# A change to a kernel

A Trainium2 kernel in raw Bass. Each change is traced through the code before it is run; then its result is given, and at the end why.

## The inputs

From the reference program:

~~~python
D_MODEL = 2048
BATCH = 1
SEQ = 256
DEPTH = 1
F32 = jnp.float32
CHUNK = 64
N_META = 16
N_MIXERS = 3
CONV_WIDTH = 31
MLA_HEADS = D_MODEL // 128
MLA_Q_LORA = D_MODEL // 4
MLA_KV_LORA = D_MODEL // 8
MLA_NOPE = 128
MLA_ROPE = 64
MLA_V = 128
ROPE_THETA = 10000.0
Q_BLOCK = 128
HGRN_HEAD_DIM = 128
HGRN_HEADS = D_MODEL // HGRN_HEAD_DIM
HGRN_BLOCK = 16
N_EXPERTS = 32
N_GROUPS = 4
EXPERTS_PER_GROUP = N_EXPERTS // N_GROUPS
TOP_K = 2
EXPERT_FF = D_MODEL // 4
MOE_BLOCK = 256
DEEPNORM_ALPHA = (2 * DEPTH) ** 0.25
DEEPNORM_BETA = (8 * DEPTH) ** -0.25
N_CONV_LAYERS = len(range(0, DEPTH, N_MIXERS))
N_MLA_LAYERS = len(range(1, DEPTH, N_MIXERS))
N_HGRN_LAYERS = len(range(2, DEPTH, N_MIXERS))
LN_EPS = 1e-5
RMS_EPS = 1e-6
kernel_name = 'hybrid_chunk_causal_conv_mla_hgrn2_moe'
~~~

The reference program's inputs, by name, type and shape:

~~~text
x: float32 [1, 256, 2048]
meta_tokens: float32 [16, 2048]
ln_mix_g: float32 [1, 2048]
ln_mix_b: float32 [1, 2048]
ln_ffn_g: float32 [1, 2048]
ln_ffn_b: float32 [1, 2048]
conv_pw1_w: float32 [1, 2048, 4096]
conv_pw1_b: float32 [1, 4096]
conv_dw_w: float32 [1, 31, 2048]
conv_dw_b: float32 [1, 2048]
conv_ln_g: float32 [1, 2048]
conv_ln_b: float32 [1, 2048]
conv_pw2_w: float32 [1, 2048, 2048]
conv_pw2_b: float32 [1, 2048]
mla_wdq: float32 [0, 2048, 512]
mla_q_norm_g: float32 [0, 512]
mla_wuq: float32 [0, 512, 3072]
mla_wdkv: float32 [0, 2048, 320]
mla_kv_norm_g: float32 [0, 256]
mla_wukv: float32 [0, 256, 4096]
mla_wo: float32 [0, 2048, 2048]
hgrn_w_in: float32 [0, 2048, 8192]
hgrn_lb_logits: float32 [1, 2048]
hgrn_norm_g: float32 [0, 128]
hgrn_wo: float32 [0, 2048, 2048]
router_w: float32 [2048, 32]
router_b: float32 [32]
moe_w_gate: float32 [1, 32, 2048, 512]
moe_w_up: float32 [1, 32, 2048, 512]
moe_w_down: float32 [1, 32, 512, 2048]
~~~

## The kernel

This version passes the check below. Parts that the changes do not touch are left out, as marked.

~~~python
import concourse.bass as bass
from concourse import mybir
from concourse.bass import ds
from contextlib import ExitStack
D = 2048
SEQ = 256
META = 16
LEN = META + SEQ
TAPS = 31
E = 32
GROUPS = 4
PER = E // GROUPS
FF = 512
P = 128
KT = D // P
TT = SEQ // P
SLOTS = 64
BLOCKS = SEQ // SLOTS
ALPHA = 2.0 ** 0.25
LN_EPS = 1e-5
PAD = TAPS - 1 - META
PAR = 5 + TAPS
RING = 12
CONV_SLOTS = 8
BIG = 4096.0
LOOKUPS = BLOCKS + 1
N_CONSTS = 11
TAP_OPS = 1 + 4 + 4 * TAPS
def build(nc, xT_in, x_in, par_in, w1, w2, b2, ln1_g, ln1_b, ln2_g, ln2_b, rw_in, rb_in, wg, wu, wd, out):
    f32, u32, i32 = mybir.dt.float32, mybir.dt.uint32, mybir.dt.int32
    ALU, ACT, AX = mybir.AluOpType, mybir.ActivationFunctionType, mybir.AxisListType
    ctx = ExitStack()
    with ctx:
        def sb(name, shape, dt=f32):
            return ctx.enter_context(nc.sbuf_tensor(name, shape, dt))
        def sem(name):
            return ctx.enter_context(nc.semaphore(name))
        h_rows = nc.dram_tensor("h_rows", (SEQ * 2, D // 2), f32, kind="Internal").ap()
        y_rows = nc.dram_tensor("y_rows", (SEQ * 2 * 2, D // 2), f32, kind="Internal").ap()
        ring = sb("ring", [P, RING, 2048])
        xT = sb("xT", [P, KT, LEN])
        squares = xT[:, :, 0:SEQ]
        hT = xT[:, :, 0:SEQ]
        conv = sb("conv", [P, KT, SEQ])
# ... lines 45 to 57 left out
        ident = sb("ident", [P, P])
        before = sb("before", [P, P])
# ... lines 60 to 62 left out
        mv = sb("mv", [P, TT, 2])
        rstd = sb("rstd", [P, TT])
# ... lines 65 to 76 left out
        hot = sb("hot", [P, 2, TT, E])
        gates = sb("gates", [P, 2, TT])
        gsum = sb("gsum", [P, TT])
        picked = sb("picked", [P, E])
        routed = sb("routed", [P, TT, E])
        rank = sb("rank", [P, TT, E])
        rows = sb("rows", [P, TT, E, 2])
        token2 = sb("token2", [P, TT])
        expert_no = sb("expert_no", [P, E])
        most = sb("most", [P, 1])
        more = sb("more", [P, BLOCKS])
        pairs_f = sb("pairs_f", [P, 1])
        pairs_i = sb("pairs_i", [P, 1], i32)
        slot_no = sb("slot_no", [P, LOOKUPS, 2, SLOTS])
        half_off = sb("half_off", [P, 1])
        pick = sb("pick", [P, 2, TT, P])
        g_at = [sb(f"g_at{q}", [P, 1], u32) for q in range(2)]
        s_at = [sb(f"s_at{q}", [P, 1], u32) for q in range(2)]
        xg = [sb(f"xg{q}", [P, 1024]) for q in range(2)]
        xgT = [conv[:, 4 * q:4 * q + 4, :].rearrange("p k (a c) -> p (k a) c", c=P) for q in range(2)]
        y = [conv[:, 8 + 4 * q:12 + 4 * q, :].rearrange("p k c -> p (k c)") for q in range(2)]
        act_sb, mid = acc[:, 0, :], acc[:, 1, :]
        midT = acc[:, 2, :].rearrange("p (c s) -> p c s", c=2)
        ps = ctx.enter_context(nc.psum_tensor("ps", [P, 8, 512], f32))
        ps_g, ps_u, ps_mid, ps_idx = ps[:, 0, 0:256], ps[:, 1, 0:256], ps[:, 2, 0:256], ps[:, 3, 0:2]
        ps_xT, ps_y = ps[:, 4:6, :], ps[:, 6:8, :]
        arrived = [sem(f"arrived{s}") for s in range(RING)]
        freed = [sem(f"freed{s}") for s in range(RING)]
        xT_in_s = [sem("xT_lo"), sem("xT_hi")]
        par_s, x_s, b2_s, gain_s, bias_s, rw_s, rb_s = (
            sem(n) for n in ("par_in", "x_in", "b2_in", "gain_in", "bias_in", "rw_in", "rb_in"))
        consts = sem("consts")
# ... lines 109 to 120 left out
        root1 = sem("root1")
        var1 = sem("var1")
        h_ready = sem("h_ready")
        h_stored = sem("h_stored")
        hT_ps = sem("hT_ps")
        hT_sb = sem("hT_sb")
        logits = sem("logits")
        scores_s = sem("scores")
        routed_s = sem("routed_s")
        ranks_ps = sem("ranks_ps")
        pairs_s = sem("pairs_s")
        alpha_h = sem("alpha_h")
        picked_s = sem("picked_s")
        idx_ps = sem("idx_ps")
        idx_sb = sem("idx_sb")
        gather_turn, scatter_turn = sem("gather_turn"), sem("scatter_turn")
        gathered = [sem(f"gathered{q}") for q in range(2)]
        scattered = [sem(f"scattered{q}") for q in range(2)]
        xT_ps = sem("xT_ps")
        xT_sb = sem("xT_sb")
        act_done = sem("act_done")
        mid_done = sem("mid_done")
        midT_ps = sem("midT_ps")
        midT_sb = sem("midT_sb")
# ... lines 145 to 148 left out
        var2, root2 = sem("var2"), sem("root2")
# ... lines 150 to 152 left out
        def wait(eng, s, value):
            if isinstance(value, int) and value <= 0:
                return
            eng.wait_ge(s, value)
# ... lines 157 to 160 left out
        CHUNKS = []
# ... lines 162 to 164 left out
        CHUNKS += [("down", f, 0) for f in range(4)]
        def slot_of(j):
            return (CONV_SLOTS + j) % RING
        def used_before(s):
            return 8 * 4 // CONV_SLOTS + KT // CONV_SLOTS if s < CONV_SLOTS else 0
        def chunk_used(eng, j, items):
            if not (isinstance(items, int) and items <= 0):
                eng.wait_ge(freed[slot_of(j)], used_before(slot_of(j)) + items)
        GATE_END, UP_END, DOWN_END = 6, 7, 11
        def expert_of(m):
            return m % E
        def block_of(m):
            return m // E
        def item_loop(eng, body, more_pairs):
            body(0)
            with eng.Fori(1, E // 2) as i:
                body(i)
            with eng.If(more_pairs > E // 2):
                with eng.Fori(E // 2, more_pairs) as i:
                    body(i)
        def load_pairs(eng):
            eng.wait_ge(pairs_s, 1)
            return eng.value_load(pairs_i[0:1, 0:1], min_val=E // 2, max_val=BLOCKS * E // 2)
        @block.sync
        def _(sp):
            def pw1_chunks(i):
                for q in range(2):
                    for c in range(4):
                        s = 4 * q + c
                        col = (c // 2) * D + (2 * i + q) * 256
                        wait(sp, freed[s], i)
                        k0 = 8 * (c % 2)
                        sp.dma_start(ring[:, s, :].rearrange("p (k n) -> p k n", k=8),
                                     w1_v[:, k0:k0 + 8, ds(col, 256)]).then_inc(arrived[s], 16)
# ... lines 199 to 212 left out
            for k in range(KT):
                s = k % CONV_SLOTS
                sp.wait_ge(freed[s], 4 + k // CONV_SLOTS)
                sp.dma_start(ring[:, s, :], w2[k * P:(k + 1) * P, :]).then_inc(arrived[s], 16)
            def expert_chunks(n):
                e = expert_of(n)
                for j, (kind, a, c0) in enumerate(CHUNKS):
                    s = slot_of(j)
                    wait(sp, freed[s], used_before(s) + n)
                    if kind == "down":
                        src = wd_v[ds(e, 1), a, :, :].rearrange("o p n -> (o p) n")
                    else:
                        src = (wg_v if kind == "gate" else wu_v)[ds(e, 1), a, :, c0 * FF:(c0 + 4) * FF]\
                            .rearrange("o p n -> (o p) n")
                    sp.dma_start(ring[:, s, :], src).then_inc(arrived[s], 16)
            def pair(i):
                for q in range(2):
                    expert_chunks(2 * i + q)
# ... lines 231 to 250 left out
        def _(pool):
            n_marks = [0]
            def mark(ins):
                n_marks[0] += 1
                ins.then_inc(marks, 1)
                pool.wait_ge(marks, n_marks[0])
            def const(ins):
                ins.then_inc(consts, 1)
# ... lines 259 to 267 left out
            const(nc.gpsimd.iota(token2[:, :], [[2 * P, TT]], base=0, channel_multiplier=2, **fl))
            const(nc.gpsimd.iota(expert_no[:, :], [[1, E]], base=0, channel_multiplier=0, **fl))
            const(nc.gpsimd.iota(grank[:, :], [[-1, GROUPS]], base=GROUPS, channel_multiplier=0, **fl))
            const(nc.gpsimd.iota(slot_no[:, :, :, :], [[SLOTS, LOOKUPS], [0, 2], [1, SLOTS]], base=0,
                                 channel_multiplier=0, **fl))
            mark(nc.gpsimd.memset(half_off[:, :], BIG + 1.0))
            const(nc.gpsimd.affine_select(out=half_off[:, :], in_=half_off[:, :], compare_op=ALU.is_ge, fill=BIG,
                                          base=-SLOTS, pattern=[[0, 1]], channel_multiplier=1))
            for q in range(2):
                const(nc.gpsimd.memset(xg[q][:, :], 0.0))
            pool.wait_ge(consts, N_CONSTS)
            more_pairs = load_pairs(pool)
            pool.wait_ge(h_stored, 16 * TT)
            last_h, last_y = pool.to_reg(SEQ * 2 - 1), pool.to_reg(SEQ * 4 - 1)
            def gather(m, q):
                pool.wait_ge(idx_sb, m + 1)
                wait(pool, xT_ps, m - 1)
                pool.sem_inc(gather_turn, 1)
                nc.gpsimd.indirect_dma_start(
                    out=xg[q][:, :], out_offset=None, in_=h_rows,
                    in_offset=bass.IndirectOffsetOnAxis(ap=g_at[q][:, 0:1], axis=0),
                    bounds_check=last_h, oob_is_err=False).then_inc(gathered[q], 16)
            def pair(i):
                for q in range(2):
                    n = 2 * i + q
                    gather(n + 1, 1 - q)
                    pool.wait_ge(y_sb[0], n + 1)
                    pool.wait_ge(y_sb[1], n + 1)
                    pool.sem_inc(scatter_turn, 1)
                    nc.gpsimd.indirect_dma_start(
                        out=y_rows, out_offset=bass.IndirectOffsetOnAxis(ap=s_at[q][:, 0:1], axis=0),
                        in_=y[q][:, :], in_offset=None,
                        bounds_check=last_y, oob_is_err=False).then_inc(scattered[q], 16)
            gather(0, 0)
            pair(0)
            with pool.Fori(1, E // 2) as i:
                pair(i)
            for q in range(2):
                pool.wait_ge(scattered[q], 16 * (E // 2))
            pool.wait_ge(gathered[0], 16 * (E // 2 + 1))
            with pool.If(more_pairs > E // 2):
                with pool.Fori(E // 2, more_pairs) as i:
                    pair(i)
                for q in range(2):
                    pool.wait_ge(scattered[q], 16 * more_pairs)
                pool.wait_ge(gathered[0], 16 * more_pairs + 16)
            pool.sem_inc(experts_done, 1)
        @block.scalar
        def _(act):
            act.wait_ge(par_s, 16)
            def gates_of(i):
                for j in range(4):
                    q, c = j // 2, j % 2
                    act.wait_ge(freed[4 * q + 3], i + 1)
                    wait(act, taps, (i - 1) * TAP_OPS + 5)
                    nc.scalar.activation(glu_sig[:, j, :], ps[:, 4 * q + 2 + c, 0:LEN], ACT.Sigmoid,
                                         bias=par[:, ds((4 * i + j) * PAR + 1, 1)]).then_inc(glu_s, 1)
# ... lines 325 to 333 left out
            for k in range(KT):
                act.wait_ge(scaled, k // 4 + 1)
                nc.scalar.activation(conv[:, k, :], conv[:, k, :], ACT.Silu,
                                     scale=par[:, k * PAR + 3:k * PAR + 4],
                                     bias=par[:, k * PAR + 4:k * PAR + 5]).then_inc(silu_c, 1)
            for t in range(TT):
                act.wait_ge(var1, t + 1)
                nc.scalar.activation(rstd[:, t:t + 1], rstd[:, t:t + 1], ACT.Sqrt).then_inc(root1, 1)
            h_store = h_rows.rearrange("(t p g) c -> t p (g c)", t=TT, g=2)
            for t in range(TT):
                act.wait_ge(h_ready, t + 1)
                act.dma_start(h_store[t], h[:, t, :]).then_inc(h_stored, 16)
                act.wait_ge(hT_ps, t + 1)
                nc.scalar.activation(hT[:, 0:8, t * P:(t + 1) * P],
                                     ps[:, 4 * t:4 * t + 2, :].rearrange("p b (k c) -> p (b k) c", c=P),
                                     ACT.Copy).then_inc(hT_sb, 1)
            act.wait_ge(logits, 1)
            nc.scalar.activation(score[:, :, :], ps[:, 0, 0:TT * E].rearrange("p (t e) -> p t e", t=TT),
                                 ACT.Sigmoid).then_inc(scores_s, 1)
            more_pairs = load_pairs(act)
            def evacuate_xT(m, q):
                act.wait_ge(xT_ps, m + 1)
                chunk_used(act, UP_END, m - 1)
                nc.scalar.activation(xgT[q][:, :, :], ps_xT.rearrange("p b (k c) -> p (b k) c", c=P),
                                     ACT.Copy).then_inc(xT_sb, 1)
            def pair(i):
                for q in range(2):
                    n = 2 * i + q
                    chunk_used(act, GATE_END, n + 1)
                    wait(act, mid_done, n)
                    nc.scalar.activation(act_sb, ps_g, ACT.Silu).then_inc(act_done, 1)
                    evacuate_xT(n + 1, 1 - q)
                    chunk_used(act, DOWN_END, n + 1)
                    wait(act, scattered[q], 16 * i)
                    nc.scalar.activation(y[q][:, 0:512], ps_y[:, 0, :], ACT.Copy).then_inc(y_sb[0], 1)
            evacuate_xT(0, 0)
            pair(0)
            with act.Fori(1, E // 2) as i:
                pair(i)
# ... lines 373 to 379 left out
        def _(dve):
            n_step = [0]
            def done(ins):
                n_step[0] += 1
                ins.then_inc(step, 1)
                dve.wait_ge(step, n_step[0])
# ... lines 386 to 427 left out
            dve.wait_ge(sums, 2)
            nc.vector.tensor_scalar(rstd_c[:, :], ps[:, 1, 0:SEQ], LN_EPS, None, ALU.add).then_inc(var_in, 1)
            dve.wait_ge(root, 1)
            done(nc.vector.reciprocal(rstd_c[:, :], rstd_c[:, :]))
            for c in range(4):
                part = conv[:, 4 * c:4 * c + 4, :]
                nc.vector.tensor_tensor(part, part, rstd_c[:, :].rearrange("p (o t) -> p o t", o=1)
                                        .broadcast_to([P, 4, SEQ]), ALU.mult).then_inc(scaled, 1)
            def norm_stats(t, var_s):
                for c in range(4):
                    ins = nc.vector.bn_stats(stats[:, t, c, :], h[:, t, c * 512:(c + 1) * 512])
                done(ins)
                done(nc.vector.bn_aggr(mv[:, t, :], stats[:, t, :, :].rearrange("p c s -> p (c s)")))
                nc.vector.tensor_scalar(rstd[:, t:t + 1], mv[:, t, 1:2], LN_EPS, None, ALU.add).then_inc(var_s, 1)
            def norm_apply(t, root_s, ready):
                dve.wait_ge(root_s, t + 1)
                done(nc.vector.reciprocal(rstd[:, t:t + 1], rstd[:, t:t + 1]))
                done(nc.vector.scalar_tensor_tensor(out=h[:, t, :], in0=h[:, t, :], scalar=mv[:, t, 0:1],
                                                    in1=gain[:, :], op0=ALU.subtract, op1=ALU.mult))
                nc.vector.scalar_tensor_tensor(out=h[:, t, :], in0=h[:, t, :], scalar=rstd[:, t:t + 1],
                                               in1=bias[:, :], op0=ALU.mult, op1=ALU.add).then_inc(ready, 1)
            dve.wait_ge(x_s, 16)
            dve.wait_ge(gain_s, 16)
            dve.wait_ge(bias_s, 16)
            for t in range(TT):
                if t == 0:
                    dve.wait_ge(pw2, 1)
                else:
                    dve.wait_ge(freed[(KT - 1) % CONV_SLOTS], 4 + KT // CONV_SLOTS)
                done(nc.vector.scalar_tensor_tensor(
                    out=h[:, t, :], in0=h[:, t, :], scalar=ALPHA,
                    in1=ps[:, 4 * t:4 * t + 4, :].rearrange("p b n -> p (b n)"), op0=ALU.mult, op1=ALU.add))
                norm_stats(t, var1)
                norm_apply(t, root1, h_ready)
            for t in range(TT):
                dve.wait_ge(hT_ps, t + 1)
# ... lines 464 to 501 left out
                                    ).then_inc(routed_s, 1)
            dve.wait_ge(routed_s, 1)
            t2 = token2[:, :].rearrange("p (t o) -> p t o", o=1).broadcast_to([P, TT, E])
            done(nc.vector.tensor_scalar(rows[:, :, :, 0], t2, -BIG, None, ALU.add))
            done(nc.vector.tensor_tensor(rows[:, :, :, 1], t2, hot[:, 1, :, :], ALU.add))
            done(nc.vector.tensor_scalar(rows[:, :, :, 1], rows[:, :, :, 1], 2.0, -BIG, ALU.mult, ALU.add))
            dve.wait_ge(ranks_ps, 1)
            ps_rank = ps[:, 1, 0:TT * E].rearrange("p (t e) -> p t e", t=TT)
            done(nc.vector.scalar_tensor_tensor(out=rank[:, :, :], in0=ps_rank, scalar=1.0,
# ... lines 511 to 517 left out
            done(ins)
            done(nc.vector.reduce_sum(pairs_f[:, :], more[:, :], AX.X))
            nc.vector.tensor_copy(pairs_i[:, :], pairs_f[:, :]).then_inc(pairs_s, 1)
            def pick_slots(m, q):
                e, b = expert_of(m), block_of(m)
                wait(dve, idx_ps, m - 1)
                nc.vector.tensor_tensor(
                    pick[:, q, :, :],
                    slot_no[:, ds(b, 1), :, :].rearrange("p o g s -> p o (g s)").broadcast_to([P, TT, P]),
                    rank[:, :, ds(e, 1)].broadcast_to([P, TT, P]), ALU.is_equal).then_inc(picked_s, 1)
            def indices(m, q, scatters):
                dve.wait_ge(idx_ps, m + 1)
                wait(dve, scattered[q], 16 * scatters)
                nc.vector.tensor_tensor(g_at[q][:, :], ps_idx[:, 0:1], half_off[:, :], ALU.add)
                nc.vector.tensor_tensor(s_at[q][:, :], ps_idx[:, 1:2], half_off[:, :], ALU.add
                                        ).then_inc(idx_sb, 1)
            pick_slots(0, 0)
            for k in range(2):
                for t in range(TT):
                    nc.vector.tensor_tensor_reduce(out=picked[:, :], in0=score[:, t, :], in1=hot[:, k, t, :],
                                                   scale=1.0, scalar=0.0, op0=ALU.mult, op1=ALU.add,
                                                   accum_out=gates[:, k, t:t + 1]).then_inc(step, 1)
                    n_step[0] += 1
                    dve.wait_ge(step, n_step[0])
            done(nc.vector.tensor_tensor(gsum[:, :], gates[:, 0, :], gates[:, 1, :], ALU.add))
            done(nc.vector.reciprocal(gsum[:, :], gsum[:, :]))
            for k in range(2):
                ins = nc.vector.tensor_tensor(gates[:, k, :], gates[:, k, :], gsum[:, :], ALU.mult)
            done(ins)
            indices(0, 0, 0)
            more_pairs = load_pairs(dve)
            def pair(i):
                for q in range(2):
                    n = 2 * i + q
                    pick_slots(n + 1, 1 - q)
                    indices(n + 1, 1 - q, i + q)
                    dve.wait_ge(act_done, n + 1)
                    chunk_used(dve, UP_END, n + 1)
                    wait(dve, midT_ps, n)
                    nc.vector.tensor_tensor(mid, act_sb, ps_u, ALU.mult).then_inc(mid_done, 1)
                    dve.wait_ge(midT_ps, n + 1)
                    chunk_used(dve, DOWN_END, n)
                    nc.vector.tensor_copy(midT, ps_mid.rearrange("p (c s) -> p c s", c=2)
                                          ).then_inc(midT_sb, 1)
                    chunk_used(dve, DOWN_END, n + 1)
                    wait(dve, scattered[q], 16 * i)
                    nc.vector.tensor_copy(y[q][:, 512:1024], ps_y[:, 1, :]).then_inc(y_sb[1], 1)
            pair(0)
            dve.wait_ge(h_stored, 16 * TT)
            nc.vector.tensor_scalar(h[:, :, :], h[:, :, :], ALPHA, None, ALU.mult).then_inc(alpha_h, 1)
            with dve.Fori(1, E // 2) as i:
                pair(i)
            with dve.If(more_pairs > E // 2):
                with dve.Fori(E // 2, more_pairs) as i:
                    pair(i)
            dve.wait_ge(alpha_h, 1)
            dve.wait_ge(gain2_s, 16)
            dve.wait_ge(bias2_s, 16)
            for t in range(TT):
                dve.wait_ge(y_in[t], 16)
                for k in range(2):
                    done(nc.vector.scalar_tensor_tensor(
                        out=h[:, t, :], in0=ring[:, 2 * t + k, :], scalar=gates[:, k, t:t + 1], in1=h[:, t, :],
                        op0=ALU.mult, op1=ALU.add))
                norm_stats(t, var2)
                norm_apply(t, root2, out_ready)
        @block.tensor
        def _(pe):
            def pw1_pair(i, q):
                wait(pe, glu_s, 4 * (i - 1) + 2 * q + 2)
                wait(pe, taps, (i - 1) * TAP_OPS + 1 + 2 * (q + 1) + 2 * TAPS * q)
                for c in range(4):
                    s = 4 * q + c
# ... lines 591 to 599 left out
            def pw1_pass(i):
                for q in range(2):
                    pw1_pair(i, q)
# ... lines 603 to 655 left out
            nc.tensor.matmul(ps[:, 2, 0:E], ones[:, :], routed[:, 0, :], start=True, stop=False)
            nc.tensor.matmul(ps[:, 2, 0:E], ones[:, :], routed[:, 1, :], start=False, stop=True
                             ).then_inc(ranks_ps, 1)
            def slot_rows(m, q):
                pe.wait_ge(picked_s, m + 1)
                wait(pe, idx_sb, m)
                for t in range(TT):
                    mm = nc.tensor.matmul(ps_idx, pick[:, q, t, :],
                                          rows[:, t, ds(expert_of(m), 1), :].rearrange("p o r -> p (o r)"),
                                          start=(t == 0), stop=(t == TT - 1))
                mm.then_inc(idx_ps, 1)
            def transpose_rows(m, q, gathers):
                pe.wait_ge(gathered[q], 16 * gathers)
                wait(pe, xT_sb, m)
                for c in range(8):
                    mm = nc.tensor.transpose(ps_xT[:, c // 4, (c % 4) * P:(c % 4 + 1) * P],
                                             xg[q][:, c:1024:8], ident[:, :])
                mm.then_inc(xT_ps, 1)
            def chunk_landed(j, n):
                s = slot_of(j)
                pe.wait_ge(arrived[s], 16 * (used_before(s) + n) + 16)
                return s
            def pair(i):
                for q in range(2):
                    n = 2 * i + q
                    pe.wait_ge(xT_sb, n + 1)
                    wait(pe, act_done, n)
                    wait(pe, mid_done, n)
                    for j in range(8):
                        kind, g, c0 = CHUNKS[j]
                        s = chunk_landed(j, n)
                        chunk = ring[:, s, :].rearrange("p (c f) -> p c f", c=4)
                        dst = ps_g if kind == "gate" else ps_u
                        for c in range(4):
                            for hh in range(2):
                                mm = nc.tensor.matmul(dst[hh * SLOTS:(hh + 1) * SLOTS, :],
                                                      xgT[q][:, c0 + c, g * SLOTS:(g + 1) * SLOTS],
                                                      chunk[:, c, hh * 256:(hh + 1) * 256],
                                                      start=(g == 0 and c0 + c == 0),
                                                      stop=(g == 1 and c0 + c == 7))
                        mm.then_inc(freed[s], 1)
                        if j == 1:
                            slot_rows(n + 1, 1 - q)
                    transpose_rows(n + 1, 1 - q, i + q + 1)
                    pe.wait_ge(mid_done, n + 1)
                    wait(pe, midT_sb, n)
                    for c in range(2):
                        mm = nc.tensor.transpose(ps_mid[:, c * P:(c + 1) * P], mid[:, c * P:(c + 1) * P], ident[:, :])
                    mm.then_inc(midT_ps, 1)
                    pe.wait_ge(midT_sb, n + 1)
                    wait(pe, y_sb[0], n)
                    wait(pe, y_sb[1], n)
                    for f in range(4):
                        s = chunk_landed(8 + f, n)
                        for nb in range(2):
                            for g in range(2):
                                mm = nc.tensor.matmul(ps_y[g * SLOTS:(g + 1) * SLOTS, nb, :],
                                                      midT[:, f % 2, (f // 2) * SLOTS:(f // 2 + 1) * SLOTS],
                                                      ring[:, s, g * 1024 + nb * 512:g * 1024 + (nb + 1) * 512],
                                                      start=(f == 0), stop=(f == 3))
                        mm.then_inc(freed[s], 1)
            slot_rows(0, 0)
            transpose_rows(0, 0, 1)
            more_pairs = load_pairs(pe)
            item_loop(pe, pair, more_pairs)
def kernel(**inputs):
    import numpy as np
    import concourse.bacc as bacc
    from concourse import mybir as _mybir
    from concourse.bass_utils import run_bass_kernel_spmd
    inp = {n: np.asarray(a) for n, a in inputs.items()}
    tokens = np.concatenate([inp["meta_tokens"], inp["x"][0]], axis=0)
    tiles = [inp["conv_pw1_b"][0][:D].reshape(KT, P), inp["conv_pw1_b"][0][D:].reshape(KT, P),
             inp["conv_dw_b"][0].reshape(KT, P), inp["conv_ln_g"][0].reshape(KT, P), inp["conv_ln_b"][0].reshape(KT, P)]
    tiles += [tap.reshape(KT, P) for tap in inp["conv_dw_w"][0]]
    par = np.stack(tiles, axis=0).transpose(2, 1, 0).reshape(P, KT * PAR)
    rw = inp["router_w"].reshape(KT, P, E).transpose(1, 0, 2).reshape(P, KT * E)
    arrays = {
        "xT": tokens.T, "x": inp["x"][0], "par": par, "w1": inp["conv_pw1_w"][0], "w2": inp["conv_pw2_w"][0],
        "b2": inp["conv_pw2_b"], "ln1_g": inp["ln_mix_g"], "ln1_b": inp["ln_mix_b"],
        "ln2_g": inp["ln_ffn_g"], "ln2_b": inp["ln_ffn_b"], "rw": rw, "rb": inp["router_b"].reshape(1, E),
        "wg": inp["moe_w_gate"][0], "wu": inp["moe_w_up"][0], "wd": inp["moe_w_down"][0],
    }
    arrays = {f"in_{n}": np.ascontiguousarray(a) for n, a in arrays.items()}
    nc = bacc.Bacc("TRN2", target_bir_lowering=False, num_devices=1)
    args = [nc.dram_tensor(n, a.shape, _mybir.dt.from_np(a.dtype), kind="ExternalInput").ap()
            for n, a in arrays.items()]
    out = nc.dram_tensor("out", (SEQ, D), _mybir.dt.float32, kind="ExternalOutput").ap()
    build(nc, *args, out)
    result = run_bass_kernel_spmd(nc, [arrays], core_ids=[0])
    return result.results[0]["out"].reshape(1, SEQ, D)
~~~

## The check

Each version is built for the chip and then run in the instruction-level simulator with its race detector on. The run must end, and the outputs must be finite and agree with the reference within bounds. A version can fail by a data race, a semaphore race, a deadlock, NaN or inf, wrong values, a read of memory that it has not written, or a refusal by the build. The simulator fills memory that was never written with NaN and refuses most reads of bytes that still belong to an earlier tile.

## Change 1, to the kernel above

~~~diff
--- before.py
+++ after.py
@@ -24,7 +24,7 @@
 CONV_SLOTS = 8
 BIG = 4096.0
 LOOKUPS = BLOCKS + 1
-N_CONSTS = 11
+N_CONSTS = 9
 TAP_OPS = 1 + 4 + 4 * TAPS
 def build(nc, xT_in, x_in, par_in, w1, w2, b2, ln1_g, ln1_b, ln2_g, ln2_b, rw_in, rb_in, wg, wu, wd, out):
     f32, u32, i32 = mybir.dt.float32, mybir.dt.uint32, mybir.dt.int32
@@ -35,7 +35,6 @@
             return ctx.enter_context(nc.sbuf_tensor(name, shape, dt))
         def sem(name):
             return ctx.enter_context(nc.semaphore(name))
-        h_rows = nc.dram_tensor("h_rows", (SEQ * 2, D // 2), f32, kind="Internal").ap()
         y_rows = nc.dram_tensor("y_rows", (SEQ * 2 * 2, D // 2), f32, kind="Internal").ap()
         ring = sb("ring", [P, RING, 2048])
         xT = sb("xT", [P, KT, LEN])
@@ -80,26 +79,24 @@
         picked = sb("picked", [P, E])
         routed = sb("routed", [P, TT, E])
         rank = sb("rank", [P, TT, E])
-        rows = sb("rows", [P, TT, E, 2])
+        rows = sb("rows", [P, TT, E])
         token2 = sb("token2", [P, TT])
         expert_no = sb("expert_no", [P, E])
         most = sb("most", [P, 1])
         more = sb("more", [P, BLOCKS])
         pairs_f = sb("pairs_f", [P, 1])
         pairs_i = sb("pairs_i", [P, 1], i32)
-        slot_no = sb("slot_no", [P, LOOKUPS, 2, SLOTS])
+        slot_no = sb("slot_no", [P, LOOKUPS, SLOTS])
         half_off = sb("half_off", [P, 1])
-        pick = sb("pick", [P, 2, TT, P])
-        g_at = [sb(f"g_at{q}", [P, 1], u32) for q in range(2)]
+        pick = sb("pick", [P, TT, 2, SLOTS])
         s_at = [sb(f"s_at{q}", [P, 1], u32) for q in range(2)]
-        xg = [sb(f"xg{q}", [P, 1024]) for q in range(2)]
-        xgT = [conv[:, 4 * q:4 * q + 4, :].rearrange("p k (a c) -> p (k a) c", c=P) for q in range(2)]
-        y = [conv[:, 8 + 4 * q:12 + 4 * q, :].rearrange("p k c -> p (k c)") for q in range(2)]
+        y = [conv[:, 4 * q:4 * q + 4, :].rearrange("p k c -> p (k c)") for q in range(2)]
+        xgT = conv[:, 8:16, :].rearrange("p k (a i s) -> p (k a) i s", a=2, i=2)
         act_sb, mid = acc[:, 0, :], acc[:, 1, :]
         midT = acc[:, 2, :].rearrange("p (c s) -> p c s", c=2)
         ps = ctx.enter_context(nc.psum_tensor("ps", [P, 8, 512], f32))
-        ps_g, ps_u, ps_mid, ps_idx = ps[:, 0, 0:256], ps[:, 1, 0:256], ps[:, 2, 0:256], ps[:, 3, 0:2]
-        ps_xT, ps_y = ps[:, 4:6, :], ps[:, 6:8, :]
+        ps_gu, ps_mid, ps_idx = ps[:, 0, :], ps[:, 1, 0:256], ps[:, 1, 256:258]
+        ps_y, ps_x = ps[:, 2:4, :], ps[:, 4:8, :]
         arrived = [sem(f"arrived{s}") for s in range(RING)]
         freed = [sem(f"freed{s}") for s in range(RING)]
         xT_in_s = [sem("xT_lo"), sem("xT_hi")]
@@ -121,7 +118,6 @@
         root1 = sem("root1")
         var1 = sem("var1")
         h_ready = sem("h_ready")
-        h_stored = sem("h_stored")
         hT_ps = sem("hT_ps")
         hT_sb = sem("hT_sb")
         logits = sem("logits")
@@ -129,15 +125,13 @@
         routed_s = sem("routed_s")
         ranks_ps = sem("ranks_ps")
         pairs_s = sem("pairs_s")
-        alpha_h = sem("alpha_h")
         picked_s = sem("picked_s")
         idx_ps = sem("idx_ps")
         idx_sb = sem("idx_sb")
-        gather_turn, scatter_turn = sem("gather_turn"), sem("scatter_turn")
-        gathered = [sem(f"gathered{q}") for q in range(2)]
+        scatter_turn = sem("scatter_turn")
         scattered = [sem(f"scattered{q}") for q in range(2)]
-        xT_ps = sem("xT_ps")
-        xT_sb = sem("xT_sb")
+        x_ps = sem("x_ps")
+        x_sb = [sem("x_sb_act"), sem("x_sb_dve")]
         act_done = sem("act_done")
         mid_done = sem("mid_done")
         midT_ps = sem("midT_ps")
@@ -170,7 +164,11 @@
         def chunk_used(eng, j, items):
             if not (isinstance(items, int) and items <= 0):
                 eng.wait_ge(freed[slot_of(j)], used_before(slot_of(j)) + items)
-        GATE_END, UP_END, DOWN_END = 6, 7, 11
+        def signal_of(j):
+            return slot_of(j + 1 if CHUNKS[j][0] == "gate" else j)
+        def n_is_first(n):
+            return isinstance(n, int) and n == 0
+        UP_END, DOWN_END = 7, 11
         def expert_of(m):
             return m % E
         def block_of(m):
@@ -218,7 +216,13 @@
                 e = expert_of(n)
                 for j, (kind, a, c0) in enumerate(CHUNKS):
                     s = slot_of(j)
-                    wait(sp, freed[s], used_before(s) + n)
+                    if n_is_first(n) and s >= CONV_SLOTS:
+                        pass
+                    elif s < CONV_SLOTS and n_is_first(n):
+                        sp.wait_ge(freed[s], used_before(s))
+                    else:
+                        r = signal_of(j)
+                        sp.wait_ge(freed[r], used_before(r) + n)
                     if kind == "down":
                         src = wd_v[ds(e, 1), a, :, :].rearrange("o p n -> (o p) n")
                     else:
@@ -268,49 +272,33 @@
             const(nc.gpsimd.iota(token2[:, :], [[2 * P, TT]], base=0, channel_multiplier=2, **fl))
             const(nc.gpsimd.iota(expert_no[:, :], [[1, E]], base=0, channel_multiplier=0, **fl))
             const(nc.gpsimd.iota(grank[:, :], [[-1, GROUPS]], base=GROUPS, channel_multiplier=0, **fl))
-            const(nc.gpsimd.iota(slot_no[:, :, :, :], [[SLOTS, LOOKUPS], [0, 2], [1, SLOTS]], base=0,
+            const(nc.gpsimd.iota(slot_no[:, :, :], [[SLOTS, LOOKUPS], [1, SLOTS]], base=0,
                                  channel_multiplier=0, **fl))
             mark(nc.gpsimd.memset(half_off[:, :], BIG + 1.0))
             const(nc.gpsimd.affine_select(out=half_off[:, :], in_=half_off[:, :], compare_op=ALU.is_ge, fill=BIG,
                                           base=-SLOTS, pattern=[[0, 1]], channel_multiplier=1))
-            for q in range(2):
-                const(nc.gpsimd.memset(xg[q][:, :], 0.0))
-            pool.wait_ge(consts, N_CONSTS)
             more_pairs = load_pairs(pool)
-            pool.wait_ge(h_stored, 16 * TT)
-            last_h, last_y = pool.to_reg(SEQ * 2 - 1), pool.to_reg(SEQ * 4 - 1)
-            def gather(m, q):
-                pool.wait_ge(idx_sb, m + 1)
-                wait(pool, xT_ps, m - 1)
-                pool.sem_inc(gather_turn, 1)
-                nc.gpsimd.indirect_dma_start(
-                    out=xg[q][:, :], out_offset=None, in_=h_rows,
-                    in_offset=bass.IndirectOffsetOnAxis(ap=g_at[q][:, 0:1], axis=0),
-                    bounds_check=last_h, oob_is_err=False).then_inc(gathered[q], 16)
+            last_y = pool.to_reg(SEQ * 4 - 1)
             def pair(i):
                 for q in range(2):
                     n = 2 * i + q
-                    gather(n + 1, 1 - q)
                     pool.wait_ge(y_sb[0], n + 1)
                     pool.wait_ge(y_sb[1], n + 1)
                     pool.sem_inc(scatter_turn, 1)
                     nc.gpsimd.indirect_dma_start(
                         out=y_rows, out_offset=bass.IndirectOffsetOnAxis(ap=s_at[q][:, 0:1], axis=0),
-                        in_=y[q][:, :], in_offset=None,
+                        in_=y[q], in_offset=None,
                         bounds_check=last_y, oob_is_err=False).then_inc(scattered[q], 16)
-            gather(0, 0)
             pair(0)
             with pool.Fori(1, E // 2) as i:
                 pair(i)
             for q in range(2):
                 pool.wait_ge(scattered[q], 16 * (E // 2))
-            pool.wait_ge(gathered[0], 16 * (E // 2 + 1))
             with pool.If(more_pairs > E // 2):
                 with pool.Fori(E // 2, more_pairs) as i:
                     pair(i)
                 for q in range(2):
                     pool.wait_ge(scattered[q], 16 * more_pairs)
-                pool.wait_ge(gathered[0], 16 * more_pairs + 16)
             pool.sem_inc(experts_done, 1)
         @block.scalar
         def _(act):
@@ -339,10 +327,7 @@
             for t in range(TT):
                 act.wait_ge(var1, t + 1)
                 nc.scalar.activation(rstd[:, t:t + 1], rstd[:, t:t + 1], ACT.Sqrt).then_inc(root1, 1)
-            h_store = h_rows.rearrange("(t p g) c -> t p (g c)", t=TT, g=2)
-            for t in range(TT):
-                act.wait_ge(h_ready, t + 1)
-                act.dma_start(h_store[t], h[:, t, :]).then_inc(h_stored, 16)
+            for t in range(TT):
                 act.wait_ge(hT_ps, t + 1)
                 nc.scalar.activation(hT[:, 0:8, t * P:(t + 1) * P],
                                      ps[:, 4 * t:4 * t + 2, :].rearrange("p b (k c) -> p (b k) c", c=P),
@@ -351,22 +336,23 @@
             nc.scalar.activation(score[:, :, :], ps[:, 0, 0:TT * E].rearrange("p (t e) -> p t e", t=TT),
                                  ACT.Sigmoid).then_inc(scores_s, 1)
             more_pairs = load_pairs(act)
-            def evacuate_xT(m, q):
-                act.wait_ge(xT_ps, m + 1)
-                chunk_used(act, UP_END, m - 1)
-                nc.scalar.activation(xgT[q][:, :, :], ps_xT.rearrange("p b (k c) -> p (b k) c", c=P),
-                                     ACT.Copy).then_inc(xT_sb, 1)
+            def copy_x(p):
+                act.wait_ge(x_ps, 2 * p + 2)
+                chunk_used(act, UP_END, 2 * p)
+                nc.scalar.activation(xgT[:, 0:8, :, :], ps_x[:, 0:2, :].rearrange(
+                    "p b (k i s) -> p (b k) i s", i=2, s=SLOTS), ACT.Copy).then_inc(x_sb[0], 1)
             def pair(i):
                 for q in range(2):
                     n = 2 * i + q
-                    chunk_used(act, GATE_END, n + 1)
+                    chunk_used(act, UP_END, n + 1)
                     wait(act, mid_done, n)
-                    nc.scalar.activation(act_sb, ps_g, ACT.Silu).then_inc(act_done, 1)
-                    evacuate_xT(n + 1, 1 - q)
+                    nc.scalar.activation(act_sb, ps_gu[:, 0:256], ACT.Silu).then_inc(act_done, 1)
+                    if q == 1:
+                        copy_x(i + 1)
                     chunk_used(act, DOWN_END, n + 1)
                     wait(act, scattered[q], 16 * i)
                     nc.scalar.activation(y[q][:, 0:512], ps_y[:, 0, :], ACT.Copy).then_inc(y_sb[0], 1)
-            evacuate_xT(0, 0)
+            copy_x(0)
             pair(0)
             with act.Fori(1, E // 2) as i:
                 pair(i)
@@ -433,12 +419,12 @@
                 part = conv[:, 4 * c:4 * c + 4, :]
                 nc.vector.tensor_tensor(part, part, rstd_c[:, :].rearrange("p (o t) -> p o t", o=1)
                                         .broadcast_to([P, 4, SEQ]), ALU.mult).then_inc(scaled, 1)
-            def norm_stats(t, var_s):
+            def norm_stats(t, var_s, eps):
                 for c in range(4):
                     ins = nc.vector.bn_stats(stats[:, t, c, :], h[:, t, c * 512:(c + 1) * 512])
                 done(ins)
                 done(nc.vector.bn_aggr(mv[:, t, :], stats[:, t, :, :].rearrange("p c s -> p (c s)")))
-                nc.vector.tensor_scalar(rstd[:, t:t + 1], mv[:, t, 1:2], LN_EPS, None, ALU.add).then_inc(var_s, 1)
+                nc.vector.tensor_scalar(rstd[:, t:t + 1], mv[:, t, 1:2], eps, None, ALU.add).then_inc(var_s, 1)
             def norm_apply(t, root_s, ready):
                 dve.wait_ge(root_s, t + 1)
                 done(nc.vector.reciprocal(rstd[:, t:t + 1], rstd[:, t:t + 1]))
@@ -457,7 +443,7 @@
                 done(nc.vector.scalar_tensor_tensor(
                     out=h[:, t, :], in0=h[:, t, :], scalar=ALPHA,
                     in1=ps[:, 4 * t:4 * t + 4, :].rearrange("p b n -> p (b n)"), op0=ALU.mult, op1=ALU.add))
-                norm_stats(t, var1)
+                norm_stats(t, var1, LN_EPS)
                 norm_apply(t, root1, h_ready)
             for t in range(TT):
                 dve.wait_ge(hT_ps, t + 1)
@@ -502,9 +488,8 @@
                                     ).then_inc(routed_s, 1)
             dve.wait_ge(routed_s, 1)
             t2 = token2[:, :].rearrange("p (t o) -> p t o", o=1).broadcast_to([P, TT, E])
-            done(nc.vector.tensor_scalar(rows[:, :, :, 0], t2, -BIG, None, ALU.add))
-            done(nc.vector.tensor_tensor(rows[:, :, :, 1], t2, hot[:, 1, :, :], ALU.add))
-            done(nc.vector.tensor_scalar(rows[:, :, :, 1], rows[:, :, :, 1], 2.0, -BIG, ALU.mult, ALU.add))
+            done(nc.vector.tensor_tensor(rows[:, :, :], t2, hot[:, 1, :, :], ALU.add))
+            done(nc.vector.tensor_scalar(rows[:, :, :], rows[:, :, :], 2.0, -BIG, ALU.mult, ALU.add))
             dve.wait_ge(ranks_ps, 1)
             ps_rank = ps[:, 1, 0:TT * E].rearrange("p (t e) -> p t e", t=TT)
             done(nc.vector.scalar_tensor_tensor(out=rank[:, :, :], in0=ps_rank, scalar=1.0,
@@ -518,20 +503,16 @@
             done(ins)
             done(nc.vector.reduce_sum(pairs_f[:, :], more[:, :], AX.X))
             nc.vector.tensor_copy(pairs_i[:, :], pairs_f[:, :]).then_inc(pairs_s, 1)
-            def pick_slots(m, q):
-                e, b = expert_of(m), block_of(m)
-                wait(dve, idx_ps, m - 1)
+            def pick_slots(p):
+                wait(dve, x_ps, 2 * p)
+                wait(dve, idx_ps, p)
                 nc.vector.tensor_tensor(
-                    pick[:, q, :, :],
-                    slot_no[:, ds(b, 1), :, :].rearrange("p o g s -> p o (g s)").broadcast_to([P, TT, P]),
-                    rank[:, :, ds(e, 1)].broadcast_to([P, TT, P]), ALU.is_equal).then_inc(picked_s, 1)
-            def indices(m, q, scatters):
-                dve.wait_ge(idx_ps, m + 1)
-                wait(dve, scattered[q], 16 * scatters)
-                nc.vector.tensor_tensor(g_at[q][:, :], ps_idx[:, 0:1], half_off[:, :], ALU.add)
-                nc.vector.tensor_tensor(s_at[q][:, :], ps_idx[:, 1:2], half_off[:, :], ALU.add
-                                        ).then_inc(idx_sb, 1)
-            pick_slots(0, 0)
+                    pick[:, :, :, :],
+                    slot_no[:, ds(block_of(2 * p), 1), :].rearrange("p (o i) s -> p o i s", o=1)
+                    .broadcast_to([P, TT, 2, SLOTS]),
+                    rank[:, :, ds(expert_of(2 * p), 2)].rearrange("p t (i o) -> p t i o", o=1)
+                    .broadcast_to([P, TT, 2, SLOTS]), ALU.is_equal).then_inc(picked_s, 1)
+            pick_slots(0)
             for k in range(2):
                 for t in range(TT):
                     nc.vector.tensor_tensor_reduce(out=picked[:, :], in0=score[:, t, :], in1=hot[:, k, t, :],
@@ -542,35 +523,42 @@
             done(nc.vector.tensor_tensor(gsum[:, :], gates[:, 0, :], gates[:, 1, :], ALU.add))
             done(nc.vector.reciprocal(gsum[:, :], gsum[:, :]))
             for k in range(2):
-                ins = nc.vector.tensor_tensor(gates[:, k, :], gates[:, k, :], gsum[:, :], ALU.mult)
+                ins = nc.vector.scalar_tensor_tensor(out=gates[:, k, :], in0=gates[:, k, :], scalar=1.0 / ALPHA,
+                                                     in1=gsum[:, :], op0=ALU.mult, op1=ALU.mult)
             done(ins)
-            indices(0, 0, 0)
             more_pairs = load_pairs(dve)
+            def copy_x(p):
+                dve.wait_ge(x_ps, 2 * p + 2)
+                chunk_used(dve, UP_END, 2 * p)
+                nc.vector.tensor_copy(xgT[:, 8:16, :, :], ps_x[:, 2:4, :].rearrange(
+                    "p b (k i s) -> p (b k) i s", i=2, s=SLOTS)).then_inc(x_sb[1], 1)
             def pair(i):
+                dve.wait_ge(idx_ps, i + 1)
+                for q in range(2):
+                    wait(dve, scattered[q], 16 * i)
+                    nc.vector.tensor_tensor(s_at[q][:, :], ps_idx[:, q:q + 1], half_off[:, :], ALU.add
+                                            ).then_inc(idx_sb, 1)
+                pick_slots(i + 1)
                 for q in range(2):
                     n = 2 * i + q
-                    pick_slots(n + 1, 1 - q)
-                    indices(n + 1, 1 - q, i + q)
                     dve.wait_ge(act_done, n + 1)
-                    chunk_used(dve, UP_END, n + 1)
                     wait(dve, midT_ps, n)
-                    nc.vector.tensor_tensor(mid, act_sb, ps_u, ALU.mult).then_inc(mid_done, 1)
+                    nc.vector.tensor_tensor(mid, act_sb, ps_gu[:, 256:512], ALU.mult).then_inc(mid_done, 1)
                     dve.wait_ge(midT_ps, n + 1)
                     chunk_used(dve, DOWN_END, n)
-                    nc.vector.tensor_copy(midT, ps_mid.rearrange("p (c s) -> p c s", c=2)
-                                          ).then_inc(midT_sb, 1)
+                    nc.vector.tensor_copy(midT, ps_mid.rearrange("p (c s) -> p c s", c=2)).then_inc(midT_sb, 1)
+                    if q == 1:
+                        copy_x(i + 1)
                     chunk_used(dve, DOWN_END, n + 1)
                     wait(dve, scattered[q], 16 * i)
                     nc.vector.tensor_copy(y[q][:, 512:1024], ps_y[:, 1, :]).then_inc(y_sb[1], 1)
+            copy_x(0)
             pair(0)
-            dve.wait_ge(h_stored, 16 * TT)
-            nc.vector.tensor_scalar(h[:, :, :], h[:, :, :], ALPHA, None, ALU.mult).then_inc(alpha_h, 1)
             with dve.Fori(1, E // 2) as i:
                 pair(i)
             with dve.If(more_pairs > E // 2):
                 with dve.Fori(E // 2, more_pairs) as i:
                     pair(i)
-            dve.wait_ge(alpha_h, 1)
             dve.wait_ge(gain2_s, 16)
             dve.wait_ge(bias2_s, 16)
             for t in range(TT):
@@ -579,7 +567,7 @@
                     done(nc.vector.scalar_tensor_tensor(
                         out=h[:, t, :], in0=ring[:, 2 * t + k, :], scalar=gates[:, k, t:t + 1], in1=h[:, t, :],
                         op0=ALU.mult, op1=ALU.add))
-                norm_stats(t, var2)
+                norm_stats(t, var2, LN_EPS / ALPHA ** 2)
                 norm_apply(t, root2, out_ready)
         @block.tensor
         def _(pe):
@@ -656,47 +644,51 @@
             nc.tensor.matmul(ps[:, 2, 0:E], ones[:, :], routed[:, 0, :], start=True, stop=False)
             nc.tensor.matmul(ps[:, 2, 0:E], ones[:, :], routed[:, 1, :], start=False, stop=True
                              ).then_inc(ranks_ps, 1)
-            def slot_rows(m, q):
-                pe.wait_ge(picked_s, m + 1)
-                wait(pe, idx_sb, m)
-                for t in range(TT):
-                    mm = nc.tensor.matmul(ps_idx, pick[:, q, t, :],
-                                          rows[:, t, ds(expert_of(m), 1), :].rearrange("p o r -> p (o r)"),
-                                          start=(t == 0), stop=(t == TT - 1))
+            def slot_rows(p):
+                pe.wait_ge(picked_s, p + 1)
+                wait(pe, idx_sb, 2 * p)
+                for q in range(2):
+                    for t in range(TT):
+                        mm = nc.tensor.matmul(ps_idx[:, q:q + 1],
+                                              pick[:, t, q:q + 1, :].broadcast_to([P, 2, SLOTS]),
+                                              rows[:, t, ds(expert_of(2 * p) + q, 1)],
+                                              start=(t == 0), stop=(t == TT - 1))
                 mm.then_inc(idx_ps, 1)
-            def transpose_rows(m, q, gathers):
-                pe.wait_ge(gathered[q], 16 * gathers)
-                wait(pe, xT_sb, m)
+            def gather(p, g):
+                pe.wait_ge(picked_s, p + 1)
+                wait(pe, x_sb[g], p)
                 for c in range(8):
-                    mm = nc.tensor.transpose(ps_xT[:, c // 4, (c % 4) * P:(c % 4 + 1) * P],
-                                             xg[q][:, c:1024:8], ident[:, :])
-                mm.then_inc(xT_ps, 1)
+                    for t in range(TT):
+                        mm = nc.tensor.matmul(ps_x[:, 2 * g + c // 4, (c % 4) * P:(c % 4 + 1) * P],
+                                              h[:, t, g * 1024 + c:(g + 1) * 1024:8],
+                                              pick[:, t, :, :].rearrange("p i s -> p (i s)"),
+                                              start=(t == 0), stop=(t == TT - 1))
+                mm.then_inc(x_ps, 1)
             def chunk_landed(j, n):
                 s = slot_of(j)
                 pe.wait_ge(arrived[s], 16 * (used_before(s) + n) + 16)
                 return s
             def pair(i):
+                slot_rows(i)
+                pe.wait_ge(x_sb[0], i + 1)
+                pe.wait_ge(x_sb[1], i + 1)
                 for q in range(2):
                     n = 2 * i + q
-                    pe.wait_ge(xT_sb, n + 1)
                     wait(pe, act_done, n)
                     wait(pe, mid_done, n)
-                    for j in range(8):
+                    for j in range(0, 8, 2):
                         kind, g, c0 = CHUNKS[j]
                         s = chunk_landed(j, n)
-                        chunk = ring[:, s, :].rearrange("p (c f) -> p c f", c=4)
-                        dst = ps_g if kind == "gate" else ps_u
+                        chunk_landed(j + 1, n)
                         for c in range(4):
                             for hh in range(2):
-                                mm = nc.tensor.matmul(dst[hh * SLOTS:(hh + 1) * SLOTS, :],
-                                                      xgT[q][:, c0 + c, g * SLOTS:(g + 1) * SLOTS],
-                                                      chunk[:, c, hh * 256:(hh + 1) * 256],
-                                                      start=(g == 0 and c0 + c == 0),
-                                                      stop=(g == 1 and c0 + c == 7))
-                        mm.then_inc(freed[s], 1)
-                        if j == 1:
-                            slot_rows(n + 1, 1 - q)
-                    transpose_rows(n + 1, 1 - q, i + q + 1)
+                                mm = nc.tensor.matmul(
+                                    ps_gu[hh * SLOTS:(hh + 1) * SLOTS, :].rearrange("p (a f) -> p a f", a=2),
+                                    xgT[:, g * 8 + c0 + c, q, :],
+                                    ring[:, s:s + 2, c * FF + hh * 256:c * FF + (hh + 1) * 256],
+                                    start=(j == 0 and c == 0), stop=(j == 6 and c == 3))
+                        mm.then_inc(freed[s + 1], 1)
+                    gather(i + 1, q)
                     pe.wait_ge(mid_done, n + 1)
                     wait(pe, midT_sb, n)
                     for c in range(2):
@@ -714,8 +706,8 @@
                                                       ring[:, s, g * 1024 + nb * 512:g * 1024 + (nb + 1) * 512],
                                                       start=(f == 0), stop=(f == 3))
                         mm.then_inc(freed[s], 1)
-            slot_rows(0, 0)
-            transpose_rows(0, 0, 1)
+            for g in range(2):
+                gather(0, g)
             more_pairs = load_pairs(pe)
             item_loop(pe, pair, more_pairs)
 def kernel(**inputs):
~~~

### Trace

1. Hunks in order.
 - `N_CONSTS` goes from 11 to 9; `h_rows` is dropped.
 - `rows` becomes [P,TT,E], `slot_no` [P,5,64], `pick` a single [P,TT,2,64]. `g_at` and `xg` go. `y` moves to conv 0:8, one shared `xgT` sits in conv 8:16.
 - PSUM: `ps_gu` bank 0, `ps_mid` and `ps_idx` bank 1, `ps_y` banks 2-3, `ps_x` banks 4-7.
 - Semaphores `h_stored`, `alpha_h`, `gather_turn`, `gathered`, `xT_ps`, `xT_sb` go; `x_ps` and `x_sb[2]` come.
 - `signal_of`, `n_is_first` and the SP waits change.
 - Pool loses the memsets, the consts wait and the gathers.
 - ACT loses the h stores and gains `copy_x`.
 - DVE: new eps argument, pick, indices per pair, gates scaled by 1/ALPHA, no scaling of h.
 - PE: gather by matmul, gate and up fused to N=512, one `freed` per chunk pair.

2. Constants. The two removed `const(nc.gpsimd.memset(xg[q]...))` account for 11-2=9. Readers of `consts` on PE and DVE are in left-out lines; the total reached is still equal to the constant. Pool's own removed wait guarded nothing it still uses: `load_pairs` waits on `pairs_s`, and the scatter reads only `s_at` and `y`.

3. Shapes of the gather. `h[:, t, g*1024+c:(g+1)*1024:8]` has 128 columns, `pick[:, t, :, :]` flattened has 128, so the output is [128,128] in bank 4+2g+c//4. Row r, chunk c holds feature g*1024+8r+c of the slot's token. The old path took row 2*token+g of `h_rows` and columns c::8, the same feature. `xgT` view: 8*256 = 16*2*64, index k*2+a = 8g+c. The copy's `(b k)` order gives c for each g. An unfilled slot has an all-zero pick column and so yields 0 from finite h.

4. Fused gate and up. The old pair ends 6 and 7, with gate chunks at even j in the new code's use, give slots 8/9, 10/11, 0/1, 2/3. `ring[:, s:s+2, c*FF+hh*256:...]` is [128,2,256] against output [64,2,256], 512 fp32, one bank. Gate goes to columns 0:256 and up to 256:512, matching the readers. The chunk list itself is partly left out; `GATE_END, UP_END = 6, 7` and the printed loop agree with the alternation. The start flag for hh=0 and hh=1 clears different quadrants (0-63, 64-127), so neither wipes the other; the Trainium skill's PSUM page states the clear goes by bank and written quadrant.

5. `freed` accounting. PE now increments only slots 9, 11, 1, 3 and 4-7 in the experts. SP at n=1, j=0: `freed[9] >= 0+1`, met after item 0's first pair. j=4: `freed[1] >= 6+1`. First item: slots 8-11 skip, slots 0-7 wait for 6 (4 pw1 passes plus 2 pw2 uses). `UP_END` is slot 3 and `DOWN_END` slot 7, both still incremented. PE waits `arrived` for both s and s+1 before the matmul, so the next DMA into either slot follows both earlier arrivals. Does any printed wait still name slots 0, 2, 8 or 10 with an expert count? None does; the SP tail is left out.

6. `pick` is single. `pick_slots(1)` in pair 0 waits `x_ps>=2` and `idx_ps>=1`: gathers (0,0), (0,1) and `slot_rows(0)` have read it. Pair 8: `pick_slots(9)` waits `x_ps>=18`, `idx_ps>=9`, exactly two gathers times nine and nine index groups. PE's gather(9,0) then waits `picked_s>=10`. Closed on both sides.

7. `ps_x` and `xgT`. gather(i+1,g) waits `x_sb[g]>=i+1`, the copy of pair i. `copy_x(i+1)` waits `x_ps>=2i+4` and slot 3 at 6+2i+2, so both items of pair i have finished with `xgT`. PE pair i+1 waits both `x_sb` at i+2. ACT reads banks 4-5 and DVE banks 6-7, disjoint.

8. Could this cycle? Pair 0: PE slot_rows(0) needs picked 1; DVE then writes indices, picks pair 1; PE gate/up item 0, gather(1,0), waits mid 1; DVE needs act 1, ACT needs up 1. Item 1: PE gather(1,1), then waits mid 2. DVE's `copy_x(1)` is after its midT copy and needs `x_ps>=4`, already issued by PE; ACT's copy comes before its y copy and needs the same. Down needs midT 2 and y 1. No loop. At pair i DVE waits `scattered[1]>=16i`, whose scatter needs y_sb of item 2i-1, finished in the previous pair.

9. Pool no longer waits `idx_sb`. Does `s_at` reach the scatter ordered? Pool waits `y_sb[1] >= n+1`, incremented by a DVE instruction that comes after both `s_at` writes, and DVE has passed semaphore waits in between: `midT_ps` depends on `mid_done`, and the Trainium skill calls the VectorE queue strict FIFO with a held start-to-start gap. The later increment also covers `s_at` as `idx_sb` covered the unsignalled `g_at` write. Reuse of `s_at[q]` waits `scattered[q] >= 16*i`.

10. Bank 1 holds two things. slot_rows(i) writes it after PE waited `midT_sb` for item 2i-1, so no DVE read of `ps_mid` is open, and after `idx_sb>=2i`. The ps_mid transpose waits `mid_done`, behind DVE's index reads. Its clearing of bits touches only closed groups. Bank 0: ACT reads gate, DVE reads up after `act_done`; PE rewrites after `act_done` and `mid_done`. The setup readers of banks 0-2 (score, rank, counts) precede the `picked_s` that PE waits on.

11. h lifetime. PE reads h until gather(more_pairs,1). The final DVE accumulation overwrites h; DVE's last `copy_x` waited `x_ps` for that gather. Closed. The gather's first h read is behind `picked_s`, a DVE increment later than both norm_apply writes.

12. Numbers. x = h + g*y/ALPHA with eps/ALPHA² normalises to the same result as ALPHA*h + g*y with eps. Index: 2*(2*token+k)-4096, plus 4096 or 4097 gives 4*token+2k+g; an empty slot gives 4096 or 4097, above 1023, skipped.

13. Operands. `pick[:, t, q:q+1, :].broadcast_to([P,2,64])` as stationary is 128 columns with a step of 0; partitions stay in dim 0. The Trainium skill does not forbid this. The pick compare has three free dims, with rank steps 32,1,0. `ds(expert_of(2*p), 2)`: 2p mod 32 is even, at most 30, so 30+2=32 fits; `+q` reaches 31. Block index at p=64 is 4, inside `LOOKUPS`=5. A conservative builder range of 31 for the modulus would overshoot; no printed line shows such a check. SBUF shrinks.

14. Weighing. The riskiest new ordering is the single `pick` buffer and h's late reads, closed by `wait(dve, x_ps, 2 * p)` and `copy_x`'s `x_ps` wait. The remaining doubt is build legality of the broadcast stationary and the two-wide dynamic slice. The forecast is that it passes.

Verdict before the run: it passes the check (chance of passing: 79 in 100).

### Result

The version was refused by the build.

~~~text
AssertionError: matmul: the stationary operand (lhsT) lowers to [[256, 128], [0, 2], [1, 64]], which must be a [K, M] pattern with exactly one free dimension (got 3 dims including the partition dim); slice or rearrange lhsT so its free dims merge (the compiler back end: "RHS AP can only have one free dimension")
  line 712, in _: item_loop(pe, pair, more_pairs)
  line 177, in item_loop: body(0)
  line 672, in pair: slot_rows(i)
  line 652, in slot_rows: mm = nc.tensor.matmul(ps_idx[:, q:q + 1],
~~~

## Trying a fix

The build refuses the stationary operand of a matmul in `slot_rows`, called from `pair(0)`. `pick` holds TT*2*SLOTS = 256 elements per partition, hence [256, 128]. `pick[:, t, q:q+1, :].broadcast_to([P, 2, SLOTS])` adds [0, 2] and [1, 64]. A step of 0 cannot merge with the 64 unit steps, so two free dimensions remain where one is allowed. The change brought this in when it dropped the doubled slots from `slot_no` and `pick`; step 13 accepted the operand and step 14 only doubted it. A repair must still put each slot's row number on partitions s and 64+s. Two matmuls per token tile, each with `pick[:, t, q, :]` and one 64-partition half of `ps_idx`, do so and keep the compact `pick`. The other printed stationary operands have one free dimension.

~~~diff
--- before.py
+++ after.py
@@ -649,9 +649,10 @@
                 wait(pe, idx_sb, 2 * p)
                 for q in range(2):
-                    for t in range(TT):
-                        mm = nc.tensor.matmul(ps_idx[:, q:q + 1],
-                                              pick[:, t, q:q + 1, :].broadcast_to([P, 2, SLOTS]),
-                                              rows[:, t, ds(expert_of(2 * p) + q, 1)],
-                                              start=(t == 0), stop=(t == TT - 1))
+                    for hh in range(2):
+                        for t in range(TT):
+                            mm = nc.tensor.matmul(ps_idx[hh * SLOTS:(hh + 1) * SLOTS, q:q + 1],
+                                                  pick[:, t, q, :],
+                                                  rows[:, t, ds(expert_of(2 * p) + q, 1)],
+                                                  start=(t == 0), stop=(t == TT - 1))
                 mm.then_inc(idx_ps, 1)
             def gather(p, g):
~~~

Each stationary operand now lowers to [[256, 128], [1, 64]], one free dimension. The halves write partitions 0-63 and 64-127, separate quadrants, and each two-tile group closes before the next start in its quadrants. The last matmul still raises `idx_ps` once, so no count moves. The new risk is small, since gate and up use the same output halves. A fault hidden in later lines, such as the two-chunk moving operand or a left-out wait, remains possible. Chance of passing: 80 in 100.

The patched version was refused by the build.

~~~text
AssertionError: matmul with a register-addressed operand needs every operand at partition 0; out starts at partition 64
  line 713, in _: item_loop(pe, pair, more_pairs)
  line 179, in item_loop: body(i)
  line 673, in pair: slot_rows(i)
  line 653, in slot_rows: mm = nc.tensor.matmul(ps_idx[hh * SLOTS:(hh + 1) * SLOTS, q:q + 1],
~~~

### A second try, on top of the first

The first fault is gone: `body(0)` now builds, and a second fault shows, brought in by the first patch's halves. In `body(i)` the expert number is a register, so `rows[:, t, ds(expert_of(2 * p) + q, 1)]` is register-addressed, and such a matmul needs every operand at partition 0. The patched output for hh = 1 starts at partition hh * SLOTS = 64. In `pair(0)` the number is a constant, which is why line 179 is reached. A repair has to write all 128 partitions from partition 0 with a stationary operand of one free dimension. So `pick` must hold each item's 64 slots twice, side by side. Two compares from the compact `slot_no` fill it, and `gather` reads one copy as a moving operand. The other printed expert matmuls use fixed addresses.

~~~diff
--- before.py
+++ after.py
@@ -89,5 +89,5 @@
         slot_no = sb("slot_no", [P, LOOKUPS, SLOTS])
         half_off = sb("half_off", [P, 1])
-        pick = sb("pick", [P, TT, 2, SLOTS])
+        pick = sb("pick", [P, TT, 2, 2, SLOTS])
         s_at = [sb(f"s_at{q}", [P, 1], u32) for q in range(2)]
         y = [conv[:, 4 * q:4 * q + 4, :].rearrange("p k c -> p (k c)") for q in range(2)]
@@ -507,10 +507,12 @@
                 wait(dve, x_ps, 2 * p)
                 wait(dve, idx_ps, p)
-                nc.vector.tensor_tensor(
-                    pick[:, :, :, :],
-                    slot_no[:, ds(block_of(2 * p), 1), :].rearrange("p (o i) s -> p o i s", o=1)
-                    .broadcast_to([P, TT, 2, SLOTS]),
-                    rank[:, :, ds(expert_of(2 * p), 2)].rearrange("p t (i o) -> p t i o", o=1)
-                    .broadcast_to([P, TT, 2, SLOTS]), ALU.is_equal).then_inc(picked_s, 1)
+                for g in range(2):
+                    ins = nc.vector.tensor_tensor(
+                        pick[:, :, :, g, :],
+                        slot_no[:, ds(block_of(2 * p), 1), :].rearrange("p (o i) s -> p o i s", o=1)
+                        .broadcast_to([P, TT, 2, SLOTS]),
+                        rank[:, :, ds(expert_of(2 * p), 2)].rearrange("p t (i o) -> p t i o", o=1)
+                        .broadcast_to([P, TT, 2, SLOTS]), ALU.is_equal)
+                ins.then_inc(picked_s, 1)
             pick_slots(0)
             for k in range(2):
@@ -649,10 +651,9 @@
                 wait(pe, idx_sb, 2 * p)
                 for q in range(2):
-                    for hh in range(2):
-                        for t in range(TT):
-                            mm = nc.tensor.matmul(ps_idx[hh * SLOTS:(hh + 1) * SLOTS, q:q + 1],
-                                                  pick[:, t, q, :],
-                                                  rows[:, t, ds(expert_of(2 * p) + q, 1)],
-                                                  start=(t == 0), stop=(t == TT - 1))
+                    for t in range(TT):
+                        mm = nc.tensor.matmul(ps_idx[:, q:q + 1],
+                                              pick[:, t, q, :, :].rearrange("p g s -> p (g s)"),
+                                              rows[:, t, ds(expert_of(2 * p) + q, 1)],
+                                              start=(t == 0), stop=(t == TT - 1))
                 mm.then_inc(idx_ps, 1)
             def gather(p, g):
@@ -661,7 +662,8 @@
                 for c in range(8):
                     for t in range(TT):
-                        mm = nc.tensor.matmul(ps_x[:, 2 * g + c // 4, (c % 4) * P:(c % 4 + 1) * P],
+                        mm = nc.tensor.matmul(ps_x[:, 2 * g + c // 4, (c % 4) * P:(c % 4 + 1) * P]
+                                              .rearrange("p (i s) -> p i s", i=2),
                                               h[:, t, g * 1024 + c:(g + 1) * 1024:8],
-                                              pick[:, t, :, :].rearrange("p i s -> p (i s)"),
+                                              pick[:, t, :, 0, :],
                                               start=(t == 0), stop=(t == TT - 1))
                 mm.then_inc(x_ps, 1)
~~~

The two copies lie side by side, so the stationary operand is 128 unit steps, and output, `pick` and `rows` all start at partition 0. `picked_s` still rises once per pair, on the later of two compares in one queue, so no wait changes. `pick` grows to 512 elements per partition, its size before the change. The gather's moving operand now has two free dimensions, as the gate and up one already built in `pair(0)`. Runtime faults, unreached so far, are the remaining risk. Chance of passing: 79 in 100.

The patched version passed the check.

The run confirms that both build rules are met and that the patched version passes the check; it was not run on a chip. The patch cures the fault for the check. It gives up the compact `pick` and adds a second compare per pair. "A repair has to write all 128 partitions from partition 0" and "So `pick` must hold each item's 64 slots twice" are too strong: a moving operand at a fixed address would also have allowed outputs at partition 64.

## Why change 1 failed

The deciding rule comes from the build: without `perf_mode=DoubleRow`, a stationary operand needs free dims that merge into one, which takes, for dims of more than one element, an outer step equal to the inner step times the inner count. The old kernel stored the repetition through the `slot_no` iota, so `pick[:, q, t, :]` was contiguous. The second rule, also from the build, ties a register-addressed operand to partition 0 for all operands; the old `ps_idx` output began there, so its dynamic `rows` slice was legal.

On a chip. The build refuses this version, so no program exists and nothing reaches a chip.

The trace in hindsight. Step 13 went wrong. It found the right operand, noted "128 columns with a step of 0", and closed with "The Trainium skill does not forbid this". Not having found a rule against an operand does not make it legal: the columns were counted, but not the free dims after merging. Comparing the steps with those of `gather`'s `pick[:, t, :, :]`, 64 then 1, would have shown that only the latter collapses. The printed code also hinted at the limit: other stationary operands, such as `xgT[:, g * 8 + c0 + c, q, :]` and `midT[:, f % 2, ...]`, reduce to one free dim.

Step 14 named "build legality of the broadcast stationary" as a remaining doubt, yet forecast a pass. Steps 4 and 5, on the fused gate and up and the `freed` counts, hold on a recount of the printed lines, and the patched version ran with them unchanged.

The first try took the output halves of the gate and up matmuls as its model. Those have fixed addresses; `slot_rows` takes its expert from a register inside the loop, so the likeness did not carry over.

To carry over. When a change slices, rearranges or broadcasts a matmul's stationary operand, write out its [step, count] pairs and check that the free dims merge into one; a step of 0 above a unit-step run does not merge, even if the column count is right. Before splitting the output over partitions instead, check whether any operand is addressed by a register; if one is, every operand of that matmul must start at partition 0.
